# Transformer layer with latent attention, window pooling and gated layer embedding

A Trainium2 kernel in Tile, and a series of changes to it. Each change is traced through the code, then its result is given.

The kernel processes 1152 tokens in three blocks of `TB` = 384, and passes intermediates between phases through DRAM scratch tiles in `sc`. Most fp32 matmul operands are split into an F32R high part by the scalar engine and a low part by the vector or GpSimd engine, and `mm3` adds three products in PSUM. `phase1` projects the inputs, `phase2` forms keys and queries, `attend_prompt` and `attend_samples` do the attention, and `phase5` applies the output projection and the embedding gate. Short dependent steps are written as generators: `later` runs one to its first `yield` and `tick` advances every queued one by a step, so the code order of their instructions is fixed by counting ticks. Reads and writes of a tile are ordered in that code order, and a tag's slots are reused once all accesses to the old tile are done.

## The inputs

The reference program's inputs, by name, type and shape:

~~~text
x_prompt: float32 [1, 1024, 2048]
x_sample: float32 [8, 16, 2048]
cache_ckv: float32 [1, 8, 1024, 256]
cache_krope: float32 [1, 8, 1024, 64]
state_pool: float32 [1, 8, 15, 1024]
p_prompt: float32 [1, 1, 1024, 256]
p_sample: float32 [1, 8, 16, 256]
norm_g: float32 [1, 2048]
w_in: float32 [1, 2048, 3904]
q_norm_g: float32 [1, 512]
w_uq: float32 [1, 512, 1536]
kv_norm_g: float32 [1, 256]
w_ukv: float32 [1, 256, 2048]
q_nope_g: float32 [1, 128]
q_rope_g: float32 [1, 64]
k_nope_g: float32 [1, 128]
k_rope_g: float32 [1, 64]
w_pool: float32 [1, 4, 256, 256]
pool_scale: float32 [1, 1024]
w_out: float32 [1, 2048, 2048]
ple_norm_g: float32 [1, 2048]
w_ple_gate: float32 [1, 2048, 2048]
b_ple_gate: float32 [1, 2048]
w_ple: float32 [1, 256, 2048]
~~~

## The kernel

This version passes the check below. Parts that the changes do not touch are left out, as marked.

~~~python
from contextlib import ExitStack
import concourse.bass as bass
from concourse import mybir
F32 = mybir.dt.float32
F32R = mybir.dt.float32r
I32 = mybir.dt.int32
AF = mybir.ActivationFunctionType
ALU = mybir.AluOpType
AX = mybir.AxisListType
PSUM = bass.MemoryType.PSUM
DRAM = bass.MemoryType.DRAM
D = 2048
SEQ = 1024
NB = 8
NS = 16
NTOK = SEQ + NB * NS
P = 128
KT = D // P
TB = 384
NT = NTOK // TB
HIST = 15
H = 8
DN = 128
DR = 64
QR = 512
KVR = 256
EPS = 1e-6
SCALE = (DN + DR) ** -0.5
NEG = -1e30
RSQRT_SEED = 1597463007.0
WKC = 4
GAINS = (("norm_g", KT), ("ple_norm_g", KT), ("q_norm_g", 4), ("kv_norm_g", 2), ("b_ple_gate", KT), ("pool_scale", 8),
         ("q_nope_g", 1), ("k_nope_g", 1))
class K:
# ... lines 35 to 38 left out
    def later(self, gen):
        if next(gen, self) is not self:
            self.queue.append(gen)
    def tick(self):
        self.queue = [g for g in self.queue if next(g, self) is not self]
    def name(self, s):
        self.n += 1
        return f"{s}_{self.n}"
    def t(self, pool, shape, tag, dt=F32, **kw):
        return pool.tile(shape, dt, tag=tag, name=self.name(tag), **kw)
    def split(self, hi, lo, src, scale=None, eng=None):
        nc = self.nc
        eng = eng or nc.vector
        if scale is None:
            nc.scalar.activation(hi, src, AF.Copy)
            eng.tensor_tensor(lo, src, hi, ALU.subtract)
        else:
            nc.scalar.activation(hi, src, AF.Copy, scale=scale)
            eng.scalar_tensor_tensor(lo, src, scale, hi, ALU.mult, ALU.subtract)
    def mm3(self, out, sh, sl, mh, ml, start, stop):
        mm = self.nc.tensor.matmul
        mm(out, sh, mh, start=start, stop=False)
        mm(out, sl, mh, start=False, stop=False)
        self.last = mm(out, sh, ml, start=False, stop=stop)
    def rsqrt(self, pool, y, v, tag):
        ve = self.nc.vector
        shape = list(y.shape)
        a = self.t(pool, shape, tag + "a")
        ve.tensor_scalar(y.bitcast(I32), v.bitcast(I32), -0.5, RSQRT_SEED, ALU.mult, ALU.add)
        for _ in range(3):
            ve.tensor_tensor(a[:], y, y, ALU.mult)
            ve.scalar_tensor_tensor(a[:], a[:], -0.5, v, ALU.mult, ALU.mult)
            ve.scalar_tensor_tensor(y, a[:], 1.5, y, ALU.add, ALU.mult)
    def spread(self, pool, ps, out, r):
        nc = self.nc
        n = r.shape[1]
        rb = self.t(pool, [P, n, P], "sq")
        nc.vector.tensor_copy(rb[:], r[:].unsqueeze(2).to_broadcast([P, n, P]))
        for j in range(n):
            nc.tensor.transpose(ps[:, j * P:(j + 1) * P], rb[:, j, :], self.ident[:])
        nc.scalar.activation(out[:], ps[:, :n * P], AF.Copy)
def load_w(k, wp, src, chunks=range(KT // WKC), scales=None, bufs=5):
    nc = k.nc
    out = {}
    for c in chunks:
        raw = k.t(wp, [P, WKC, P], "wraw", bufs=3)
        nc.sync.dma_start(raw[:], src[:, c * WKC:(c + 1) * WKC, :])
        hi = k.t(wp, [P, WKC, P], "wh", F32R, bufs=bufs)
        lo = k.t(wp, [P, WKC, P], "wl", F32R, bufs=bufs)
        if scales is None:
            k.split(hi[:], lo[:], raw[:])
        else:
            for j in range(WKC):
                kt = c * WKC + j
                k.split(hi[:, j, :], lo[:, j, :], raw[:, j, :], scales[:, kt:kt + 1])
        out[c] = (hi, lo)
    return out
def project(k, ps, w, xh, xl, kts=range(KT)):
    for i, kt in enumerate(kts):
        hi, lo = w[kt // WKC]
        j = kt % WKC
        k.mm3(ps, hi[:, j, :], lo[:, j, :], xh[:, i, :], xl[:, i, :], i == 0, i == len(kts) - 1)
def phase1(k, sc):
    tc, nc, io = k.tc, k.nc, k.io
    es, left = ExitStack(), ExitStack()
    ap = [left.enter_context(tc.tile_pool(name="p1a", bufs=1, reuse_waits="tile")),
          es.enter_context(tc.tile_pool(name="p1b", bufs=1, side="right", reuse_waits="tile"))]
    wp = es.enter_context(tc.tile_pool(name="p1w", bufs=1, side="right", reuse_waits="tile"))
    rp = es.enter_context(tc.tile_pool(name="p1r", bufs=1, side="right", reuse_waits="tile"))
    mp = es.enter_context(tc.tile_pool(name="p1m", bufs=1, space=PSUM, reuse_waits="tile"))
    xh, xl = zip(*[[k.t(ap[t > 0], [P, KT, TB], f"A{t}{x}", F32R) for x in "hl"] for t in range(NT)])
    R = [k.t(rp, [P, TB], f"R{t}") for t in range(NT)]
    def mm_bank():
        return k.t(mp, [P, 512], "mm", bufs=4)
    def aux_bank():
        return k.t(mp, [P, 512], "aux", bufs=2)
    cts = [("ckv", 20), ("ckv", 21), ("kr", 0)] + [("cq", 16 + i) for i in range(4)]
    cts += [("gp", 8 + i) for i in range(8)] + [("u", i) for i in range(8)]
    def weights(kind, ct):
        if kind != "kr":
            return load_w(k, wp, io["w_in"][ct])
        out = []
        for c in range(KT // WKC):
            raw = k.t(wp, [P, WKC, DR], "wraw", bufs=3)
            nc.sync.dma_start(raw[:], io["w_kr"][:, c * WKC:(c + 1) * WKC, :])
            hl = k.t(wp, [P, WKC, P], "wh", F32R, bufs=5)
            k.split(hl[:, :, :DR], hl[:, :, DR:], raw[:])
            out.append(hl)
        return out
    k.ones = k.t(k.cp, [P, P], "ones")
    nc.vector.memset(k.ones[:], 1.0)
    nc.scalar.activation(k.ones[:], k.ones[:], AF.Copy)
    w0 = {}
    with tc.tile_pool(name="p1x", bufs=1, side="right", reuse_waits="tile") as xp:
        for t in range(NT):
            for a, b in ([(0, 1), (1, 2)] if t == 0 else [(0, 2)]) + [(j, j + 2) for j in range(2, KT, 2)]:
                raw = k.t(xp, [P, 2, TB], "xraw", bufs=8)
                nc.sync.dma_start(raw[:, :b - a, :], io["xT"][t][:, a:b, :])
                if t == 0 and a % WKC == 0:
                    w0.update(load_w(k, wp, io["w_in"][cts[0][1]], [a // WKC]))
                if t == 0 and a == 0:
                    consts(k)
                for i in range(a, b):
                    k.split(xh[t][:, i, :], xl[t][:, i, :], raw[:, i - a, :], k.norm_g[:, i:i + 1])
    nc.sync.dma_start(k.ident[:], io["ident"])
    stats = [(k.t(rp, [P, 3, 4], f"part{t}"), k.t(rp, [P, 3], f"ssq{t}"), k.t(rp, [P, 3], f"inv{t}")) for t in range(NT)]
    def row_factor(xp, t, j):
        part, v, r = stats[t]
        for i in range(4):
            raw = k.t(xp, [P, D // 4], "xnat", bufs=3)
            nc.scalar.dma_start(raw[:], io["xN"][3 * t + j][:, i * D // 4:(i + 1) * D // 4])
            nc.scalar.activation(raw[:], raw[:], AF.Square, accum_out=part[:, j, i:i + 1])
        if j == 2:
            nc.vector.tensor_reduce(v[:], part[:], AX.X, ALU.add)
            nc.vector.tensor_scalar(v[:], v[:], 1.0 / D, EPS, ALU.mult, ALU.add)
            k.rsqrt(xp, r[:], v[:], "rs")
            yield
            yield
            yield
            k.spread(xp, aux_bank(), R[t], r)
    def latent_factor(lp, kind, t, acc):
        yield
        yield
        a = aux_bank()
        for j in range(3):
            nc.tensor.matmul(a[:, j:j + 1], acc[:, j * P:(j + 1) * P], k.ones[:, :1], start=True, stop=True)
        r = stats[t][2]
        v = k.t(lp, [P, 3], "lv")
        s = k.t(lp, [P, 3], "ls")
        nc.vector.tensor_tensor(v[:], r[:], r[:], ALU.mult)
        nc.vector.scalar_tensor_tensor(v[:], a[:, :3], 1.0 / (KVR if kind == "ckv" else QR), v[:], ALU.mult, ALU.mult)
        nc.vector.tensor_scalar_add(v[:], v[:], EPS)
        k.rsqrt(lp, s[:], v[:], "lrs")
        nc.vector.tensor_tensor(s[:], s[:], r[:], ALU.mult)
        yield
        yield
        out = k.t(lp, [P, TB], "srow")
        k.spread(lp, aux_bank(), out, s)
        nc.sync.dma_start(sc["s_" + kind][t][:], out[:])
    def gated(pool, kind, n, t, w):
        ps = mm_bank()
        project(k, ps[:, :TB], w, xh[t], xl[t])
        k.tick()
        ev = k.t(pool, [P, TB], "ev", bufs=3)
        nc.vector.tensor_tensor(ev[:], ps[:, :TB], R[t][:], ALU.mult)
        nc.scalar.activation(ev[:], ev[:], AF.Silu)
        nc.sync.dma_start(sc[kind][t][:, n, :], ev[:])
    with tc.tile_pool(name="p1c", bufs=1, side="right", reuse_waits="tile") as lp:
        kc = k.t(lp, [P, 9, DR], "kc")
        ks = k.t(lp, [P, 9, DR], "ks")
        rope_tables(k, lp, kc, ks, io["k_rope_g2"], 1.0)
        acc = {}
        for i, (kind, ct) in enumerate(cts[:7]):
            w, wn = (w0 if i == 0 else wn), weights(*cts[i + 1])
            for t in range(NT):
                ps = mm_bank()
                if kind == "kr":
                    for kt in range(KT):
                        st = w[kt // WKC][:, kt % WKC, :]
                        nc.tensor.matmul(ps[:, :TB], st, xh[t][:, kt, :], start=kt == 0, stop=False)
                        nc.tensor.matmul(ps[:, :TB], st, xl[t][:, kt, :], start=False, stop=kt == KT - 1)
                    k.tick()
                    k.later(rope_key(k, lp, aux_bank, ps, R[t], kc, ks, t, sc))
                    continue
                project(k, ps[:, :TB], w, xh[t], xl[t])
                k.tick()
                for j in range(6 * i + 2 * t, min(6 * i + 2 * t + 2, 9)):
                    k.later(row_factor(lp, *divmod(j, 3)))
                first = ct in (20, 16)
                last = ct in (21, 19)
                n = ct - (20 if kind == "ckv" else 16)
                ev = k.t(lp, [P, TB], "ev", bufs=3)
                nc.scalar.activation(ev[:], ps[:, :TB], AF.Copy)
                nc.sync.dma_start(sc[kind][t][:, n, :], ev[:])
                if first:
                    acc[t] = k.t(lp, [P, TB], f"acc{t}")
                    nc.vector.tensor_tensor(acc[t][:], ev[:], ev[:], ALU.mult)
                else:
                    sq = k.t(lp, [P, TB], "sq")
                    nc.vector.tensor_tensor(sq[:], ev[:], ev[:], ALU.mult)
                    nc.vector.tensor_tensor(acc[t][:], acc[t][:], sq[:], ALU.add)
                if last:
                    k.later(latent_factor(lp, kind, t, acc[t]))
        for i in range(2):
            w, wn = wn, weights(*cts[8 + i])
            for t in range(NT):
                gated(lp, "gp", i, t, w)
    with tc.tile_pool(name="p1p", bufs=1, side="right", reuse_waits="tile") as pp:
        inv = k.t(pp, [P, 16], "inv")
        nc.sync.dma_start(inv[:], io["inv_cnt"])
        pool = Pool(k, pp, aux_bank, inv, sc)
        late = None
        for i, (kind, ct) in enumerate(cts[9:]):
            w, wn = wn, weights(*(cts[10 + i] if 10 + i < len(cts) else ("gm", 22)))
            for t in range(NT):
                if kind == "gp":
                    gated(pp, kind, ct - 8, t, w)
                    continue
                ps = mm_bank()
                project(k, ps[:, :TB], w, xh[t], xl[t])
# ... lines 239 to 241 left out
                if ct % 2 == 0 and t == 0:
                    pool.weights(ct // 2)
                pool.tile(ct, t, ps, R[t])
                late = (ct // 2, t) if ct % 2 else None
        w, wn = wn, weights("gm", 23)
        for t in range(NT):
            gated(pp, "gm", 0, t, w)
            if t == 0:
                pool.mix(*late)
    gp = es.enter_context(tc.tile_pool(name="p1g", bufs=1, side="right", reuse_waits="tile"))
    for i in range(1, 8):
        w, wn = wn, weights("gm", 23 + i) if i < 7 else None
        for t in range(NT):
            gated(gp, "gm", i, t, w)
            if i == 7 and t == 0:
                left.close()
                yield
    es.close()
    yield
def rope_tables(k, pool, tcos, tsin, gain2, scale):
# ... lines 262 to 266 left out
    for tab, i in ((tcos, 0), (tsin, 1)):
        gb = g[:, i:i + 1, :].to_broadcast([P, 9, DR])
        nc.vector.scalar_tensor_tensor(tab[:], tab[:], float(scale), gb, ALU.mult, ALU.mult)
def rotate(k, out, xn, tmp, c, s, eng):
    h = DR // 2
    eng.tensor_tensor(tmp[..., :h], xn[..., h:], s[..., :h], ALU.mult)
    eng.tensor_tensor(tmp[..., h:], xn[..., :h], s[..., h:], ALU.mult)
    eng.tensor_tensor(xn, xn, c, ALU.mult)
    eng.tensor_tensor(out, xn, tmp, ALU.add)
def rope_key(k, lp, aux_bank, ps, R, kc, ks, t, sc):
    nc = k.nc
    x = k.t(lp, [P, TB], "ev", bufs=3)
# ... lines 279 to 309 left out
class Pool:
    def __init__(self, k, pp, aux_bank, inv, sc):
        self.k, self.pp, self.aux, self.inv, self.sc = k, pp, aux_bank, inv, sc
        self.d = {}
        self.prev = None
    def weights(self, g):
        k, pp = self.k, self.pp
        raw = k.t(pp, [P, 2, 256], "pwraw")
        k.nc.sync.dma_start(raw[:], k.io["w_pool"][g])
        self.wh = k.t(pp, [P, 2, 256], "pwh", F32R)
        self.wl = k.t(pp, [P, 2, 256], "pwl", F32R)
        k.split(self.wh[:], self.wl[:], raw[:])
    def window(self, u, n, out, w, lead=()):
        k, pp, nc = self.k, self.pp, self.k.nc
        L = n + HIST
# ... lines 325 to 393 left out
class Embed:
    def __init__(self, k, es, sc, banks, bufs=2):
        self.k, self.sc, self.banks, self.bufs = k, sc, banks, bufs
        self.at = None
        self.pl = es.enter_context(k.tc.tile_pool(name="p5a", bufs=1, side="right", reuse_waits="tile"))
        self.pp = es.enter_context(k.tc.tile_pool(name="p5p", bufs=1, space=PSUM, reuse_waits="tile"))
    def block(self, t, cts=range(KT), bank=None):
        k, nc, io, pl = self.k, self.k.nc, self.k.io, self.pl
        if t != self.at:
# ... lines 403 to 421 left out
class Shared:
    def __init__(self, k):
        self.left = ExitStack()
        pl = self.left.enter_context(k.tc.tile_pool(name="mid", bufs=1, reuse_waits="tile"))
        self.wkh = k.t(pl, [P, 2, H * DN], "wkh", F32R)
        self.wkl = k.t(pl, [P, 2, H * DN], "wkl", F32R)
    def late(self, k, es):
        pr = es.enter_context(k.tc.tile_pool(name="midr", bufs=1, side="right", reuse_waits="tile"))
        NQ = H * NS
# ... lines 431 to 436 left out
def phase2(k, sc, sh, fill):
    tc, nc, io = k.tc, k.nc, k.io
    NQ = H * NS
    es = ExitStack()
    pl = es.enter_context(tc.tile_pool(name="p2a", bufs=1, reuse_waits="tile"))
    def bank(tag):
        return k.t(pp, [P, 512], tag, bufs=5 if tag == "pb" else 2)
# ... lines 444 to 447 left out
    def latent(nm, j, n, g, sfx="", bufs=2):
        t, cols = blk(j)
        pool = pl if nm == "ckv" and not sfx else pq
        raw = k.t(pool, [P, n, P], "raw" + nm + sfx, bufs=bufs if nm == "ckv" else 1)
        s = k.t(pl, [P, P], "srow", bufs=2)
        nc.sync.dma_start(raw[:], sc[nm][t][:, :, cols])
        nc.sync.dma_start(s[:], sc["s_" + nm][t][:, cols])
        for i in range(n):
            nc.vector.scalar_tensor_tensor(raw[:, i, :], raw[:, i, :], g[:, i:i + 1], s[:], ALU.mult, ALU.mult)
        hi = k.t(pool, [P, n, P], nm + "h" + sfx, F32R, bufs=bufs)
        lo = k.t(pool, [P, n, P], nm + "l" + sfx, F32R, bufs=bufs)
        k.split(hi[:], lo[:], raw[:])
        if nm == "ckv":
            nc.sync.dma_start(io["ckvT"][t][:, :, cols], raw[:])
        return hi, lo, raw
# ... lines 463 to 522 left out
    def queries(j):
        ch, cl, _ = cq[j]
        qn = k.t(pw, [P, H, DN + DR], "qn", bufs=2)
        for g in range(4):
            ps = bank("pb")
            for rt in range(4):
                k.mm3(ps[:, :TB], ch[:, rt, :], cl[:, rt, :], wq[g][0][:, rt, :], wq[g][1][:, rt, :], rt == 0, rt == 3)
            nc.scalar.activation(qn[:, 2 * g:2 * g + 2, :], ps[:, :TB].rearrange("p (h d) -> p h d", h=2), AF.Copy)
        r, rr = inv_norms(qn[:, :, :DN], qn[:, :, DN:])
        halves(qn[:, :, :DN], r)
        qr = k.t(pw, [P, H, DR], "qr", bufs=2)
        nc.vector.tensor_tensor(qr[:], qn[:, :, DN:], rr, ALU.mult)
        tmp = k.t(pw, [P, H, DR], "qtmp")
        rotate(k, qr[:], qr[:], tmp[:], qc[:, j:j + 1, :].to_broadcast([P, H, DR]),
               qs[:, j:j + 1, :].to_broadcast([P, H, DR]), nc.vector)
        return j, qn, qr
    def queries_out(j, qn):
        pos = slice(j * P, (j + 1) * P)
        qT = k.t(pw, [P, H, P], "T", bufs=2)
        for c in range(2):
            a = bank("pt")
            for i in range(4):
                nc.tensor.transpose(a[:, i * P:(i + 1) * P], qn[:, 4 * c + i, :DN], k.ident[:])
            nc.scalar.activation(qT[:, 4 * c:4 * c + 4, :], a[:].rearrange("p (h d) -> p h d", h=4), AF.Copy, scale=gqk[:])
        if j < 8:
            nc.sync.dma_start(sc["qT"][:, :, pos].rearrange("h p q -> p h q"), qT[:])
        return qT
    def rotary_out(j, qr):
        pos = slice(j * P, (j + 1) * P)
        rT = k.t(pw, [P, 4, P], "rT")
        a = bank("pt")
        for i in range(4):
            nc.tensor.transpose(a[:, i * P:(i + 1) * P], qr[:, 2 * i:2 * i + 2, :].rearrange("p h d -> p (h d)"), k.ident[:])
        nc.vector.tensor_copy(rT[:], a[:].rearrange("p (h d) -> p h d", h=4))
        nc.sync.dma_start(sc["qrT"][:, :, pos].rearrange("(a h) p q -> (h p) a q", h=2), rT[:])
    def hl(tag, shape, src):
        hi, lo = k.t(pw, shape, tag + "h", F32R), k.t(pw, shape, tag + "l", F32R)
        k.split(hi[:], lo[:], src)
        return hi, lo
    def latent_queries(g, q):
        w = hl("sw", [P, 4, KVR], raw_w([P, 4, KVR], io["w_kT"][:, 4 * g:4 * g + 4, :])[:])
        for rt in range(2):
            ps = k.t(pp, [P, 4, P], "pb", bufs=5)
            rs = slice(rt * P, (rt + 1) * P)
            for i in range(4):
                k.mm3(ps[:, i, :], w[0][:, i, rs], w[1][:, i, rs], q[0][:, i, :], q[1][:, i, :], True, True)
            for i in range(4):
                hs = slice((4 * g + i) * NS, (4 * g + i + 1) * NS)
                nc.vector.tensor_copy(sh.qp[:, rt, :, hs], ps[:, i, :].rearrange("p (b s) -> p b s", b=NB))
    def own_keys(c8):
        ch, cl, craw = c8
        mask = k.t(pw, [P, NB], "mask")
        nc.sync.dma_start(mask[:], io["own"])
        a = bank("pt")
        for rt in range(2):
            nc.tensor.transpose(a[:, rt * P:(rt + 1) * P], craw[:, rt, :], k.ident[:])
        k.split(sh.cnw[0][:, :KVR], sh.cnw[1][:, :KVR], a[:, :KVR])
        kraw = raw_w([P, P], sc["krT2"][NT - 1][:, TB - P:])
        kst = k.t(pw, [P, P], "kst", F32R)
        nc.scalar.activation(kst[:], kraw[:], AF.Copy)
        nc.vector.tensor_tensor(kst[DR:, :], kraw[DR:, :], kst[DR:, :], ALU.subtract)
        v = k.t(pw, [P, H], "v1", bufs=2)
        r = k.t(pw, [P, H], "r1", bufs=2)
        for c in range(2):
            ps = bank("pb")
            sl = slice(c * 512, (c + 1) * 512)
            for rt in range(2):
                k.mm3(ps[:], ch[:, rt, :], cl[:, rt, :], wk[0][:, rt, sl], wk[1][:, rt, sl], rt == 0, rt == 1)
            sq = k.t(pw, [P, 4, DN], "sq")
            nc.scalar.activation(sq[:], ps[:].rearrange("p (h d) -> p h d", h=4), AF.Square)
            nc.vector.tensor_reduce(v[:, 4 * c:4 * c + 4], sq[:], AX.X, ALU.add)
        nc.vector.tensor_scalar(v[:], v[:], 1.0 / DN, EPS, ALU.mult, ALU.add)
        k.rsqrt(pw, r[:], v[:], "rs")
        for c in range(2):
            bs = slice(4 * c, 4 * c + 4)
            q = hl("sw", [P, 2, 4, NQ], sh.qp[:, :, bs, :])
            qr = hl("sq", [P, 4 * NQ], sh.qr[:, bs, :].rearrange("p b q -> p (b q)"))
            ps, ro = bank("pb"), bank("pb")
            for rt in range(2):
                k.mm3(ps[:], ch[:, rt, :], cl[:, rt, :], *[x[:, rt, :, :].rearrange("p b q -> p (b q)") for x in q],
                      rt == 0, rt == 1)
            nc.tensor.matmul(ro[:], kst[:], qr[0][:], start=True, stop=False)
            nc.tensor.matmul(ro[:], kst[:], qr[1][:], start=False, stop=True)
            for i in range(4):
                nc.vector.tensor_tensor(sh.lnew[:, 4 * c + i, :].rearrange("p (h s) -> p h s", s=NS),
                                        ps[:, i * NQ:(i + 1) * NQ].rearrange("p (h s) -> p h s", s=NS),
                                        r[:].unsqueeze(2).to_broadcast([P, H, NS]), ALU.mult)
            lv = sh.lnew[:, bs, :].rearrange("p b q -> p (b q)")
            nc.vector.tensor_tensor(lv, lv, ro[:], ALU.add)
        nc.vector.tensor_tensor(sh.lnew[:], sh.lnew[:], mask[:].unsqueeze(2).to_broadcast([P, NB, NQ]), ALU.add)
    def rotary8():
# ... lines 614 to 616 left out
        for h in range(H):
            nc.gpsimd.tensor_copy(sh.qr[:, :, h * NS:(h + 1) * NS], raw[:, h, :].rearrange("p (b s) -> p b s", b=NB))
    yield
    pp = es.enter_context(tc.tile_pool(name="p2p", bufs=1, space=PSUM, reuse_waits="tile"))
    pq = es.enter_context(tc.tile_pool(name="p2c", bufs=1, reuse_waits="tile"))
    pw = es.enter_context(tc.tile_pool(name="p2b", bufs=1, reuse_waits="tile"))
    cq = {8: latent("cq", 8, 4, k.q_norm_g)}
    wq = [(k.t(pq, [P, 4, TB], f"wqh{g}", F32R), k.t(pq, [P, 4, TB], f"wql{g}", F32R)) for g in range(4)]
    for g in range(4):
        for i in range(2):
            sl = slice(2 * i, 2 * i + 2)
            k.split(wq[g][0][:, sl, :], wq[g][1][:, sl, :], raw_w([P, 2, TB], io["w_uq"][g][:, sl, :])[:])
    ckv[8] = latent("ckv", 8, 2, k.kv_norm_g, "8", 1)
    qc = k.t(pq, [P, 9, DR], "qc")
    qs = k.t(pq, [P, 9, DR], "qs")
    rope_tables(k, pq, qc, qs, io["q_rope_g2"], SCALE)
    def key_steps(j):
        kp = keys(j)
        yield
        keys_out(*kp)
    def query_steps(j):
        _, qn, qr = queries(j)
        yield
        yield
        qT = queries_out(j, qn)
        if j == 8:
            q8.extend(hl(("sq", "q8")[g], [P, 4, P], qT[:, 4 * g:4 * g + 4, :]) for g in range(2))
        yield
        yield
        rotary_out(j, qr)
        if j == 8:
            rotary8()
    def run(gen):
        k.tick()
        k.later(gen)
    q8 = []
    k.later(key_steps(0))
    run(key_steps(1))
    run(query_steps(8))
    cq[0] = latent("cq", 0, 4, k.q_norm_g)
    run(query_steps(0))
    cq[1] = latent("cq", 1, 4, k.q_norm_g)
    run(query_steps(1))
    fill()
    for j in range(2, 8):
        ckv[j], cq[j] = latent("ckv", j, 2, k.kv_norm_g), latent("cq", j, 4, k.q_norm_g)
        run(key_steps(j))
        if j < 4:
            latent_queries(j - 2, q8[j - 2])
        if j == 4:
            own_keys(ckv[8])
        run(query_steps(j))
    yield
    while k.queue:
        k.tick()
    es.close()
    yield
def out_units(k, pl, pp, wp, sc):
    nc, io = k.nc, k.io
    mix = [(k.t(pl, [P, 8, TB], f"M{t}h", F32R), k.t(pl, [P, 8, TB], f"M{t}l", F32R)) for t in range(NT)]
    def fill(t, cs):
        for c in cs:
            raw = k.t(pl, [P, TB], "mraw", bufs=6)
            nc.sync.dma_start(raw[:], sc["mixp"][t][:, c, :])
            k.split(mix[t][0][:, c, :], mix[t][1][:, c, :], raw[:], eng=(nc.gpsimd, nc.vector)[c % 2])
    state = {"last": False}
    def units():
        w = load_w(k, wp, io["w_out"][0], range(2), bufs=4)
        for ct in range(KT):
            wn = load_w(k, wp, io["w_out"][ct + 1], range(2), bufs=4) if ct + 1 < KT else None
            for t in range(NT):
                ps = k.t(pp, [P, 1024], "s", bufs=2) if state["last"] else k.t(pp, [P, 512], "f")
                project(k, ps[:, :TB], w, *mix[t], range(8))
                h = k.t(pl, [P, TB], "fev", bufs=2)
                nc.sync.dma_start(h[:], io["xT"][t][:, ct, :])
                nc.vector.tensor_tensor(h[:], ps[:, :TB], h[:], ALU.add)
                nc.sync.dma_start(sc["hp"][t][:, ct, :], h[:])
                yield
            w = wn
    return fill, units(), state
def attend_prompt(k, sc):
    tc, nc, io = k.tc, k.nc, k.io
    es, left = ExitStack(), ExitStack()
    pl = left.enter_context(tc.tile_pool(name="p3a", bufs=1, reuse_waits="tile"))
    HW = 512
    krh = k.t(pl, [P, SEQ], "krh", F32R)
    krl = k.t(pl, [P, SEQ], "krl", F32R)
    def rope_keys():
        for t in range(NT):
            n = min(TB, SEQ - t * TB)
            raw = k.t(pl, [P, HW], "raw", bufs=4)
            nc.sync.dma_start(raw[:, :n], sc["krT2"][t][:, :n])
            sl = slice(t * TB, t * TB + n)
            k.split(krh[:, sl], krl[:, sl], raw[:, :n], eng=nc.gpsimd)
    def load(h, f):
        cols = slice(f * HW, (f + 1) * HW)
        eng = nc.gpsimd
        def pair(tag, src, shape):
            raw = k.t(pl, shape, "raw", bufs=4)
            nc.sync.dma_start(raw[:], src)
            hi = k.t(pl, shape, tag + "h", F32R, bufs=3)
            lo = k.t(pl, shape, tag + "l", F32R, bufs=3)
            k.split(hi[:], lo[:], raw[:], eng=eng)
            return hi, lo
        q = pair("q", sc["qT"][h][:, cols], [P, HW])
        kk = pair("k", sc["kT"][h][:, cols], [P, HW])
        raw = k.t(pl, [P, HW], "raw", bufs=4)
        for i in range(2):
            nc.sync.dma_start(raw[i * DR:(i + 1) * DR, :], sc["qrT"][h][:, cols])
        st = k.t(pl, [P, HW], "stk", F32R, bufs=3)
        nc.scalar.activation(st[:], raw[:], AF.Copy)
        eng.tensor_tensor(st[DR:, :], raw[DR:, :], st[DR:, :], ALU.subtract)
        v = pair("v", sc["v"][h][:, f * 4:(f + 1) * 4, :], [P, 4, DN])
        return q, kk, st, v
    class Head:
        def __init__(self, h, first):
            self.h = h
            self.parts = [first]
            self.pts = {}
            self.gate = k.t(wl, [P, SEQ], "gate")
            self.out = k.t(wl, [P, SEQ], "out")
            for t in range(NT):
# ... lines 739 to 761 left out
        def turn(self, j, e):
            qq = slice((j % 2) * P, (j % 2 + 1) * P)
            for c in range(0, j + 1, 4):
                n = min(4, j + 1 - c)
                if (j // 2, c) not in self.pts:
                    self.pts[j // 2, c] = [k.t(wl, [P, 4, 256], f"pt{x}", F32R, bufs=3) for x in "hl"]
                pth, ptl = self.pts[j // 2, c]
                tp = k.t(pp, [P, 4, P], "t", bufs=2)
                for x in range(n):
                    nc.tensor.transpose(tp[:, x, :], e[:, (c + x) * P:(c + x + 1) * P], k.ident[:])
                nc.scalar.activation(pth[:, :n, qq], tp[:, :n, :], AF.Copy)
                nc.vector.tensor_tensor(ptl[:, :n, qq], tp[:, :n, :], pth[:, :n, qq], ALU.subtract)
        def values(self, i):
            o = k.t(pp, [P, 256], "o", bufs=1)
            last = 2 * i + 1
            for kt in range(last + 1):
                vh, vl = self.parts[kt // 4][3]
                pth, ptl = self.pts[i, kt // 4 * 4]
                qq = slice(P if kt == last else 0, 256)
                x = kt % 4
                k.mm3(o[:, qq], vh[:, x, :], vl[:, x, :], pth[:, x, qq], ptl[:, x, qq], kt == 0, kt == last)
            w = slice(i * 256, (i + 1) * 256)
            nc.vector.tensor_tensor(self.out[:, w], o[:], self.gate[:, w], ALU.mult)
            if i == 3:
                for t in range(NT):
                    n = min(TB, SEQ - t * TB)
                    nc.sync.dma_start(sc["mixm"][t][:, self.h, :n], self.out[:, t * TB:t * TB + n])
    part = load(0, 0)
    rope_keys()
    yield
    wp = es.enter_context(tc.tile_pool(name="w", bufs=1, side="right", reuse_waits="tile"))
    fs = ExitStack()
    fp = fs.enter_context(tc.tile_pool(name="p3f", bufs=1, side="right", reuse_waits="tile"))
    pp = fs.enter_context(tc.tile_pool(name="p3p", bufs=1, space=PSUM, reuse_waits="tile"))
    wl = left.enter_context(tc.tile_pool(name="p3b", bufs=1, reuse_waits="tile"))
    fill, units, state = out_units(k, fp, pp, wp, sc)
    late = None
    for h in range(H):
        hd = Head(h, part)
        for j in range(8):
            e = hd.scores(j)
            if h == 0 and j < 6:
                fill(j // 2, range(j % 2 * 4, j % 2 * 4 + 4))
            if late:
                late[0].values(late[1])
                late = None
            if j == 0:
                hd.parts.append(load(h, 1))
            if j == 4 and h + 1 < H:
                part = load(h + 1, 0)
            if j > (2 if h == 0 else 4 if h == H - 1 else 1):
                next(units, None)
            hd.turn(j, e)
            if j % 2:
                late = hd, j // 2
    late[0].values(late[1])
    left.close()
    yield wp
    state["last"] = True
    for _ in units:
        pass
    fs.close()
    yield
    es.close()
    yield
def blk(j):
    t, o = divmod(j, TB // P)
    return t, slice(o * P, (o + 1) * P)
def attend_samples(k, sc, sh, between, fill):
    tc, nc, io = k.tc, k.nc, k.io
    es = ExitStack()
    bp = es.enter_context(tc.tile_pool(name="p4w", bufs=1, side="right", reuse_waits="tile"))
    kp = tc.tile_pool(name="p4k", bufs=1, reuse_waits="tile")
    kb = kp.__enter__()
    pp = es.enter_context(tc.tile_pool(name="p4p", bufs=1, space=PSUM, reuse_waits="tile"))
    NQ = H * NS
    NK = 9
    HK = 4
    KW = 448
    wkh, wkl, qp, qr, lnew, cnw = sh.wkh, sh.wkl, sh.qp, sh.qr, sh.lnew, sh.cnw
    def heads(a):
        return a.rearrange("p (h s) -> p h s", s=NS)
    def queries(b):
        m = m3[b % 2]
        k.split(m[0][:, :, P:], m[1][:, :, P:], qp[:, :, b, :])
        qhl = k.t(kb, [P, 2 * NQ], "qhl", F32R, bufs=2)
        k.split(qhl[:, :NQ], qhl[:, NQ:], qr[:, b, :])
        return m, qhl
# ... lines 850 to 863 left out
    def scores(b, f, l, q, ch, cl, ks):
# ... lines 865 to 887 left out
        for j in range(HK):
            nc.vector.tensor_tensor(heads(l[:, f * HK + j, :]), heads(ls[:, j, :NQ]),
                                    r[:, j, :].unsqueeze(2).to_broadcast([P, H, NS]), ALU.mult)
        lv = l[:, f * HK:(f + 1) * HK, :]
        eng = nc.vector if b == NB - 1 and f else nc.gpsimd
        eng.tensor_tensor(lv, lv, ls[:, :, NQ:2 * NQ], ALU.add)
        eng.tensor_tensor(lv, lv, ls[:, :, 2 * NQ:], ALU.add)
    def weigh(b, l):
        ns = []
        for f in range(2):
            raw = k.t(bp, [P, HK, KVR], "raw", bufs=2)
            nc.sync.dma_start(raw[:], io["cache_n"][b][:, f * HK:(f + 1) * HK, :])
            n = cn[(2 * b + f) % 3]
            k.split(n[0][:, :, :KVR], n[1][:, :, :KVR], raw[:], eng=nc.gpsimd)
            ns.append(n)
        mx = k.t(bp, [P, NQ], "mx")
        nc.vector.tensor_reduce(mx[:], l[:].rearrange("p k q -> p q k"), AX.X, ALU.max)
        a = k.t(pp, [P, P], "aux")
        nc.tensor.transpose(a[:], mx[:], k.ident[:])
        m = k.t(bp, [P, 1], "m")
        nc.vector.tensor_reduce(m[:], a[:], AX.X, ALU.max)
        mb = k.t(bp, [P, P], "mb")
        nc.vector.tensor_copy(mb[:], m[:].to_broadcast([P, P]))
        a = k.t(pp, [P, 1, P], "aux")
        nc.tensor.transpose(a[:, 0, :], mb[:], k.ident[:])
        eh = k.t(bp, [P, NK, NQ], "eh", F32R)
        el = k.t(bp, [P, NK, NQ], "el", F32R)
        for c in range(0, NK, 3):
            lc = l[:, c:c + 3, :]
            nc.vector.tensor_tensor(lc, lc, a[:].to_broadcast([P, 3, NQ]), ALU.subtract)
            nc.scalar.activation(lc, lc, AF.Exp)
            k.split(eh[:, c:c + 3, :], el[:, c:c + 3, :], lc)
        o = k.t(pp, [P, KVR + 2], "aux")
        for j in range(NK):
            mh, ml = [x[:, j % HK, :] for x in ns[j // HK]] if j < 8 else [x[:] for x in cnw]
            k.mm3(o[:], eh[:, j, :], el[:, j, :], mh, ml, j == 0, j == NK - 1)
        rs = k.t(bp, [P, 1], "rsum")
        nc.vector.reciprocal(rs[:], o[:, KVR:KVR + 1])
        on = k.t(bp, [P, KVR], "on")
        nc.vector.tensor_scalar_mul(on[:], o[:, :KVR], rs[:])
        a = k.t(pp, [P, 2, P], "aux")
        for rt in range(2):
            nc.tensor.transpose(a[:, rt, :], on[:, rt * P:(rt + 1) * P], k.ident[:])
        for rt in range(2):
            nc.vector.tensor_copy(pv[:, rt, :, b, :], heads(a[:, rt, :]))
    first = keys(0, 0)
    pv = k.t(bp, [P, 2, H, NB, NS], "pv")
    m3 = [[k.t(kb, [P, 2, P + NQ], f"m3{x}{i}", F32R) for x in "hl"] for i in range(2)]
    for i in range(2):
        nc.vector.tensor_copy(m3[i][0][:, :, :P], wkh[:, :, 2 * KW:])
        nc.vector.tensor_copy(m3[i][1][:, :, :P], wkl[:, :, 2 * KW:])
    cn = [[k.t(bp, [P, HK, KVR + 2], f"cn{x}{i}", F32R) for x in "hl"] for i in range(3)]
    for pair in cn:
        for tl, v in zip(pair, (1.0, 0.0)):
            nc.scalar.activation(tl[:, :, KVR:], k.ones[:, :2 * HK].rearrange("p (a b) -> p a b", b=2), AF.Copy, scale=v)
    pend = None
    for b in range(NB):
        q = queries(b)
        l = k.t(bp, [P, NK, NQ], "l", bufs=2)
        for f in range(2):
            scores(b, f, l, q, *(keys(b, f) if b + f else first))
            if f == 0 and pend:
                weigh(*pend)
        between(b)
        nc.gpsimd.tensor_copy(l[:, 8, :], lnew[:, b, :])
        pend = (b, l)
    kp.__exit__(None, None, None)
    yield
    weigh(*pend)
    with tc.issue_after(sh.last.ins):
        fill(lambda: k.t(pp, [P, 3, 512], "k", bufs=2)[:, 0, :])
    gate = k.t(bp, [P, H, P], "gate")
    nc.sync.dma_start(gate[:], sc["gm"][NT - 1][:, :, TB - P:])
    for g in range(4):
        raw = k.t(bp, [P, 2, 2 * DN], "raw", bufs=2)
        nc.sync.dma_start(raw[:], io["w_kv"][:, :, 1024 + g * 256:1280 + g * 256])
        wvh = k.t(bp, [P, 2, 2 * DN], "wvh", F32R, bufs=3)
        wvl = k.t(bp, [P, 2, 2 * DN], "wvl", F32R, bufs=3)
        k.split(wvh[:], wvl[:], raw[:])
        ps = k.t(pp, [P, 3, 512], "k", bufs=2)[:, 0, :2 * P].rearrange("p (a q) -> p a q", a=2)
        for i in range(2):
            h = 2 * g + i
            hs = slice(i * DN, (i + 1) * DN)
            ph = k.t(bp, [P, 2, NB * NS], "ph", F32R, bufs=2)
            pl_ = k.t(bp, [P, 2, NB * NS], "pl", F32R, bufs=2)
            k.split(ph[:], pl_[:], pv[:, :, h, :, :].rearrange("p r b s -> p r (b s)"))
            for rt in range(2):
                k.mm3(ps[:, i, :], wvh[:, rt, hs], wvl[:, rt, hs], ph[:, rt, :], pl_[:, rt, :], rt == 0, rt == 1)
        gs = gate[:, 2 * g:2 * g + 2, :]
        nc.vector.tensor_tensor(gs, ps, gs, ALU.mult)
        nc.sync.dma_start(sc["mixm"][NT - 1][:, 2 * g:2 * g + 2, TB - P:], gs)
    es.close()
    yield
def phase5(k, sc, wp):
    tc, nc, io = k.tc, k.nc, k.io
    es = ExitStack()
    ep = es.enter_context(tc.tile_pool(name="p6e", bufs=1, reuse_waits="tile"))
    ms = ExitStack()
    mp = ms.enter_context(tc.tile_pool(name="p6m", bufs=1, reuse_waits="tile"))
    def bank():
        return k.t(pp, [P, 512], "mm", bufs=7)
    def ev():
        return k.t(ep, [P, TB], "ev", bufs=5)
    def block(pool, t, tag, n):
        return k.t(pool, [P, n, TB], f"{tag}{t}h", F32R), k.t(pool, [P, n, TB], f"{tag}{t}l", F32R)
    def fill(b, c, src):
        raw = ev()
        nc.sync.dma_start(raw[:], src)
        k.split(b[0][:, c, :], b[1][:, c, :], raw[:])
    mix = [block(mp, t, "M", KT // 2) for t in range(NT)]
    for t in range(NT):
        for c in range(KT // 2):
            fill(mix[t], c, sc["mixm"][t][:, c, :])
    yield
    pp = es.enter_context(tc.tile_pool(name="p6p", bufs=1, space=PSUM, reuse_waits="tile"))
    ap = es.enter_context(tc.tile_pool(name="p6a", bufs=1, side="right", reuse_waits="tile"))
# ... lines 1004 to 1006 left out
    def w_out(ct):
        return load_w(k, wp, io["w_out"][ct], (2, 3), bufs=4)
    def w_gate(ct):
        return load_w(k, wp, io["w_ple_gate"][ct], scales=k.ple_norm_g, bufs=4)
    w = w_out(0)
    for ct in range(KT):
        wn = w_out(ct + 1) if ct + 1 < KT else None
        for t in range(NT):
# ... lines 1015 to 1025 left out
            else:
                sq = k.t(ep, [P, TB], "sq")
                nc.scalar.activation(sq[:], h[:], AF.Square)
                nc.gpsimd.tensor_tensor(acc[t][:], acc[t][:], sq[:], ALU.add)
        w = wn
    ms.close()
    w = w_gate(0)
    lp = es.enter_context(tc.tile_pool(name="p6l", bufs=1, reuse_waits="tile"))
    res.append(block(lp, NT - 1, "A", KT))
    for c in range(KT):
        fill(res[-1], c, sc["h"][:, c, :])
    R = acc
    for t in range(NT):
        a = k.t(pp, [P, 512], "aux")
        for j in range(3):
            nc.tensor.matmul(a[:, j:j + 1], acc[t][:, j * P:(j + 1) * P], k.ones[:, :1], start=True, stop=True)
        v = k.t(ep, [P, 3], "v", bufs=2)
        r = k.t(ep, [P, 3], "r", bufs=2)
        nc.vector.tensor_scalar(v[:], a[:, :3], 1.0 / D, EPS, ALU.mult, ALU.add)
        k.rsqrt(ep, r[:], v[:], "rs")
        k.spread(ep, k.t(pp, [P, 512], "aux"), R[t], r)
    for ct in range(KT):
        wn = w_gate(ct + 1) if ct + 1 < KT else None
        for t in range(NT):
            hi, lo = res[t]
            ps = bank()
            project(k, ps[:, :TB], w, hi, lo)
            e, g = ev(), ev()
            nc.sync.dma_start(e[:], sc["ple"][t][:, ct, :])
            h = ev()
            nc.gpsimd.tensor_tensor(h[:], hi[:, ct, :], lo[:, ct, :], ALU.add)
            nc.vector.tensor_tensor(g[:], ps[:, :TB], R[t][:], ALU.mult)
            nc.scalar.activation(g[:], g[:], AF.Sigmoid, bias=k.b_ple_gate[:, ct:ct + 1])
            nc.vector.tensor_tensor(g[:], g[:], e[:], ALU.mult)
            nc.vector.tensor_tensor(g[:], g[:], h[:], ALU.add)
            nc.sync.dma_start(io["yT"][ct][:, t, :], g[:])
        w = wn
    es.close()
    yield
def scratch(dp, k):
    sc = {}
    for n, w in (("ckv", 2), ("cq", 4), ("gp", 8), ("gm", 8), ("mixp", 8), ("mixm", 8), ("hp", KT), ("ple", KT)):
        sc[n] = [k.t(dp, [P, w, TB], f"{n}{t}") for t in range(NT)]
    for n in ("s_ckv", "s_cq", "krT2"):
        sc[n] = [k.t(dp, [P, TB], f"{n}{t}") for t in range(NT)]
    sc["h"] = k.t(dp, [P, KT, TB], "h2")
    sc["kT"] = k.t(dp, [H, DN, SEQ], "kT")
    sc["v"] = k.t(dp, [H, P, 8, DN], "v")
    sc["qT"] = k.t(dp, [H, DN, SEQ], "qT")
    sc["qrT"] = k.t(dp, [H, DR, NTOK], "qrT")
    return sc
def layer(tc, io):
    k = K(tc, io)
    with tc.tile_pool(name="dram", bufs=1, space=DRAM) as dp, tc.tile_pool(name="const", bufs=1) as cp:
# ... lines 1080 to 1108 left out
def layouts(np, i):
# ... lines 1110 to 1122 left out
    def cols(a):
        return c(a.reshape(-1, P).T)
# ... lines 1125 to 1142 left out
    pos = np.concatenate([np.arange(SEQ), np.tile(np.arange(1024, 1024 + NS), NB)]).astype(np.float32)
# ... lines 1144 to 1148 left out
    o["inv_cnt"] = np.tile(np.float32(1) / np.arange(1, 17, dtype=np.float32), (P, 1))
# ... lines 1150 to 1152 left out
_OUTS = {"yT": (KT, P, NT, TB), "ckvT": (NT, P, 2, TB), "krope": (P, 9, DR), "npool": (8, P, 9, HIST)}
# ... lines 1154 to 1163 left out
def kernel(**inputs):
# ... lines 1165 to 1170 left out
    io = {n: nc.dram_tensor(n, a.shape, F32, kind="ExternalInput").ap() for n, a in arrays.items()}
    for n, s in _OUTS.items():
        io[n] = nc.dram_tensor(n, s, F32, kind="ExternalOutput").ap()
# ... lines 1174 to 1178 left out
~~~

## The check

Each version is built for the chip and then run in the instruction-level simulator with its race detector on. The run must end, and the outputs must be finite and agree with the reference within bounds. A version can fail by a data race (a PSUM bank conflict among them), a semaphore race, a deadlock, NaN or inf, wrong values, a read of memory that it has not written, or a refusal by the build. The simulator fills memory that was never written with NaN and refuses most reads of bytes that still belong to an earlier tile. Tile gives a tile its slot at its first write; tiles of one tag take their slots in the order in which the code first writes them, while other ready work may be reordered; a deadlock over slots is found when the kernel is built.

## Change 1, to the kernel above

~~~diff
--- before.py
+++ after.py
@@ -132,7 +132,7 @@
     with tc.tile_pool(name="p1x", bufs=1, side="right", reuse_waits="tile") as xp:
         for t in range(NT):
             for a, b in ([(0, 1), (1, 2)] if t == 0 else [(0, 2)]) + [(j, j + 2) for j in range(2, KT, 2)]:
-                raw = k.t(xp, [P, 2, TB], "xraw", bufs=8)
+                raw = k.t(xp, [P, 2, TB], "xraw", bufs=4)
                 nc.sync.dma_start(raw[:, :b - a, :], io["xT"][t][:, a:b, :])
                 if t == 0 and a % WKC == 0:
                     w0.update(load_w(k, wp, io["w_in"][cts[0][1]], [a // WKC]))
@@ -637,7 +637,8 @@
     def query_steps(j):
         _, qn, qr = queries(j)
         yield
-        yield
+        if j != 8:
+            yield
         qT = queries_out(j, qn)
         if j == 8:
             q8.extend(hl(("sq", "q8")[g], [P, 4, P], qT[:, 4 * g:4 * g + 4, :]) for g in range(2))
@@ -658,11 +659,12 @@
     cq[1] = latent("cq", 1, 4, k.q_norm_g)
     run(query_steps(1))
     fill()
+    latent_queries(0, q8[0])
     for j in range(2, 8):
         ckv[j], cq[j] = latent("ckv", j, 2, k.kv_norm_g), latent("cq", j, 4, k.q_norm_g)
         run(key_steps(j))
-        if j < 4:
-            latent_queries(j - 2, q8[j - 2])
+        if j == 2:
+            latent_queries(1, q8[1])
         if j == 4:
             own_keys(ckv[8])
         run(query_steps(j))
@@ -809,7 +811,7 @@
                 hd.parts.append(load(h, 1))
             if j == 4 and h + 1 < H:
                 part = load(h + 1, 0)
-            if j > (2 if h == 0 else 4 if h == H - 1 else 1):
+            if j > (1 if h == 0 else 4 if h >= H - 2 else 1):
                 next(units, None)
             hd.turn(j, e)
             if j % 2:
~~~

The change halves the `xraw` buffers, brings `queries_out(8)` one tick forward, moves both `latent_queries` calls earlier, and alters at which steps of `attend_prompt` the `units` generator advances. Two things are to be checked: whether `q8[0]` exists when `latent_queries(0, q8[0])` is called, and whether `fill` has written all eight chunks of each `mix[t]` before the `units` step that projects from it.

`run` calls `k.tick()` and then `k.later(gen)`, which runs a generator to its first `yield`. `query_steps(8)` stops after `queries(8)`. The tick inside `run(query_steps(0))` resumes it, skips the conditional `yield`, and runs `queries_out(j, qn)` and `q8.extend(...)`, which takes both pairs. `run(query_steps(1))` still follows, so `q8[0]` exists when `latent_queries(0, q8[0])` is called.

In head 0 `fill(j // 2, range(j % 2 * 4, j % 2 * 4 + 4))` writes chunks 0 to 3 of `mix[2]` at j = 4 and chunks 4 to 7 at j = 5. With `j > 1` the first `next(units, None)` comes at j = 2, and each call handles one `t`: `mix[0]` at j = 2, `mix[1]` at j = 3, `mix[2]` at j = 4. The first two are complete by then.

At j = 4 `project(k, ps[:, :TB], w, *mix[t], range(8))` reads all eight chunks of `M2h`. Chunks 4 to 7 are first written one step later in the code, so the read has no write to wait for and meets bytes this tile has not written.

Verdict: it reads memory that it has not written, or goes out of bounds.

Result: the version read memory that it had not written, or went out of bounds.

~~~text
RuntimeError: Attempt to read data for sbuf tensor M2h_2114_12944 (id: 1673) accessed memory that's potentially conflicting with
  - wvh_2095_12867 (line 48, 
~~~

## Change 2, to the kernel above

~~~diff
--- before.py
+++ after.py
@@ -132,7 +132,7 @@
     with tc.tile_pool(name="p1x", bufs=1, side="right", reuse_waits="tile") as xp:
         for t in range(NT):
             for a, b in ([(0, 1), (1, 2)] if t == 0 else [(0, 2)]) + [(j, j + 2) for j in range(2, KT, 2)]:
-                raw = k.t(xp, [P, 2, TB], "xraw", bufs=8)
+                raw = k.t(xp, [P, 2, TB], "xraw", bufs=4)
                 nc.sync.dma_start(raw[:, :b - a, :], io["xT"][t][:, a:b, :])
                 if t == 0 and a % WKC == 0:
                     w0.update(load_w(k, wp, io["w_in"][cts[0][1]], [a // WKC]))
@@ -146,7 +146,7 @@
         part, v, r = stats[t]
         for i in range(4):
             raw = k.t(xp, [P, D // 4], "xnat", bufs=3)
-            nc.scalar.dma_start(raw[:], io["xN"][3 * t + j][:, i * D // 4:(i + 1) * D // 4])
+            nc.sync.dma_start(raw[:], io["xN"][3 * t + j][:, i * D // 4:(i + 1) * D // 4])
             nc.scalar.activation(raw[:], raw[:], AF.Square, accum_out=part[:, j, i:i + 1])
         if j == 2:
             nc.vector.tensor_reduce(v[:], part[:], AX.X, ALU.add)
@@ -154,27 +154,20 @@
             k.rsqrt(xp, r[:], v[:], "rs")
             yield
             yield
-            yield
             k.spread(xp, aux_bank(), R[t], r)
     def latent_factor(lp, kind, t, acc):
         yield
-        yield
         a = aux_bank()
-        for j in range(3):
-            nc.tensor.matmul(a[:, j:j + 1], acc[:, j * P:(j + 1) * P], k.ones[:, :1], start=True, stop=True)
-        r = stats[t][2]
-        v = k.t(lp, [P, 3], "lv")
-        s = k.t(lp, [P, 3], "ls")
-        nc.vector.tensor_tensor(v[:], r[:], r[:], ALU.mult)
-        nc.vector.scalar_tensor_tensor(v[:], a[:, :3], 1.0 / (KVR if kind == "ckv" else QR), v[:], ALU.mult, ALU.mult)
+        nc.tensor.matmul(a[:, :TB], k.ones[:], acc[:], start=True, stop=True)
+        v = k.t(lp, [P, TB], "v")
+        s = k.t(lp, [P, TB], "s")
+        nc.vector.tensor_tensor(v[:], R[t][:], R[t][:], ALU.mult)
+        nc.vector.scalar_tensor_tensor(v[:], a[:, :TB], 1.0 / (KVR if kind == "ckv" else QR), v[:],
+                                       ALU.mult, ALU.mult)
         nc.vector.tensor_scalar_add(v[:], v[:], EPS)
-        k.rsqrt(lp, s[:], v[:], "lrs")
-        nc.vector.tensor_tensor(s[:], s[:], r[:], ALU.mult)
-        yield
-        yield
-        out = k.t(lp, [P, TB], "srow")
-        k.spread(lp, aux_bank(), out, s)
-        nc.sync.dma_start(sc["s_" + kind][t][:], out[:])
+        k.rsqrt(lp, s[:], v[:], "rs")
+        nc.vector.tensor_tensor(s[:], s[:], R[t][:], ALU.mult)
+        nc.sync.dma_start(sc["s_" + kind][t][:], s[:])
     def gated(pool, kind, n, t, w):
         ps = mm_bank()
         project(k, ps[:, :TB], w, xh[t], xl[t])
@@ -219,10 +212,9 @@
                     nc.vector.tensor_tensor(acc[t][:], acc[t][:], sq[:], ALU.add)
                 if last:
                     k.later(latent_factor(lp, kind, t, acc[t]))
-        for i in range(2):
-            w, wn = wn, weights(*cts[8 + i])
-            for t in range(NT):
-                gated(lp, "gp", i, t, w)
+        w, wn = wn, weights(*cts[8])
+        for t in range(NT):
+            gated(lp, "gp", 0, t, w)
     with tc.tile_pool(name="p1p", bufs=1, side="right", reuse_waits="tile") as pp:
         inv = k.t(pp, [P, 16], "inv")
         nc.sync.dma_start(inv[:], io["inv_cnt"])
@@ -637,7 +629,8 @@
     def query_steps(j):
         _, qn, qr = queries(j)
         yield
-        yield
+        if j != 8:
+            yield
         qT = queries_out(j, qn)
         if j == 8:
             q8.extend(hl(("sq", "q8")[g], [P, 4, P], qT[:, 4 * g:4 * g + 4, :]) for g in range(2))
@@ -658,11 +651,12 @@
     cq[1] = latent("cq", 1, 4, k.q_norm_g)
     run(query_steps(1))
     fill()
+    latent_queries(0, q8[0])
     for j in range(2, 8):
         ckv[j], cq[j] = latent("ckv", j, 2, k.kv_norm_g), latent("cq", j, 4, k.q_norm_g)
         run(key_steps(j))
-        if j < 4:
-            latent_queries(j - 2, q8[j - 2])
+        if j == 2:
+            latent_queries(1, q8[1])
         if j == 4:
             own_keys(ckv[8])
         run(query_steps(j))
@@ -679,13 +673,12 @@
             raw = k.t(pl, [P, TB], "mraw", bufs=6)
             nc.sync.dma_start(raw[:], sc["mixp"][t][:, c, :])
             k.split(mix[t][0][:, c, :], mix[t][1][:, c, :], raw[:], eng=(nc.gpsimd, nc.vector)[c % 2])
-    state = {"last": False}
     def units():
         w = load_w(k, wp, io["w_out"][0], range(2), bufs=4)
         for ct in range(KT):
             wn = load_w(k, wp, io["w_out"][ct + 1], range(2), bufs=4) if ct + 1 < KT else None
             for t in range(NT):
-                ps = k.t(pp, [P, 1024], "s", bufs=2) if state["last"] else k.t(pp, [P, 512], "f")
+                ps = k.t(pp, [P, 512], "f", bufs=1)
                 project(k, ps[:, :TB], w, *mix[t], range(8))
                 h = k.t(pl, [P, TB], "fev", bufs=2)
                 nc.sync.dma_start(h[:], io["xT"][t][:, ct, :])
@@ -693,7 +686,7 @@
                 nc.sync.dma_start(sc["hp"][t][:, ct, :], h[:])
                 yield
             w = wn
-    return fill, units(), state
+    return fill, units()
 def attend_prompt(k, sc):
     tc, nc, io = k.tc, k.nc, k.io
     es, left = ExitStack(), ExitStack()
@@ -794,7 +787,7 @@
     fp = fs.enter_context(tc.tile_pool(name="p3f", bufs=1, side="right", reuse_waits="tile"))
     pp = fs.enter_context(tc.tile_pool(name="p3p", bufs=1, space=PSUM, reuse_waits="tile"))
     wl = left.enter_context(tc.tile_pool(name="p3b", bufs=1, reuse_waits="tile"))
-    fill, units, state = out_units(k, fp, pp, wp, sc)
+    fill, units = out_units(k, fp, pp, wp, sc)
     late = None
     for h in range(H):
         hd = Head(h, part)
@@ -809,7 +802,7 @@
                 hd.parts.append(load(h, 1))
             if j == 4 and h + 1 < H:
                 part = load(h + 1, 0)
-            if j > (2 if h == 0 else 4 if h == H - 1 else 1):
+            if j > (2 if h == 0 else 3 if h == H - 1 else 1):
                 next(units, None)
             hd.turn(j, e)
             if j % 2:
@@ -817,7 +810,6 @@
     late[0].values(late[1])
     left.close()
     yield wp
-    state["last"] = True
     for _ in units:
         pass
     fs.close()
~~~

The change computes latent factors from `R[t]` with a full `ones` matmul, shortens the first `gp` loop to one block, and adjusts buffers, DMA queues and schedules elsewhere. Two things are to be checked: whether `R[t]` is written before `latent_factor` reads it, and whether each `gp` block is computed once, with `w` holding that block's own weights, across both loops.

The first loop ticks once per (i, t); number these steps from 0. The `row_factor` calls with `j == 2` are queued at steps 1, 2 and 4, and two yields put `k.spread(xp, aux_bank(), R[t], r)` in the ticks of steps 3, 4 and 6. The first `latent_factor` for each `t` is queued in step 3 + t and reads `R[t]` in the tick of step 4 + t. For t = 2 both fall in step 6, where the earlier-queued `row_factor` runs first. `R[t]` is always written first.

The `gp` entries are `cts[7]` to `cts[14]`, with ct 8 to 15. The shortened loop projects block 0 with the weights of `cts[7]` and leaves `wn` holding those of `cts[8]`, ct 9. The next loop starts at `cts[9]`, ct 10, so `gated(pp, kind, ct - 8, t, w)` writes block 2 from ct 9's weights.

Blocks 0 and 2 to 7 are written. Block 1 of `sc["gp"][t]`, 128 × 384 floats, is not, and loading it, in lines left out, gives NaN. Block 2's wrong weights are a second fault, but its values are finite and show only when outputs are compared.

Verdict: it produces NaN or inf.

Result: the version produced NaN or inf.

~~~text
NonfiniteError: gp0_7_66 has 49152 nan elements, 100%
~~~

## Change 3, to the kernel above

~~~diff
--- before.py
+++ after.py
@@ -146,7 +146,7 @@
         part, v, r = stats[t]
         for i in range(4):
             raw = k.t(xp, [P, D // 4], "xnat", bufs=3)
-            nc.scalar.dma_start(raw[:], io["xN"][3 * t + j][:, i * D // 4:(i + 1) * D // 4])
+            nc.sync.dma_start(raw[:], io["xN"][3 * t + j][:, i * D // 4:(i + 1) * D // 4])
             nc.scalar.activation(raw[:], raw[:], AF.Square, accum_out=part[:, j, i:i + 1])
         if j == 2:
             nc.vector.tensor_reduce(v[:], part[:], AX.X, ALU.add)
@@ -154,27 +154,20 @@
             k.rsqrt(xp, r[:], v[:], "rs")
             yield
             yield
-            yield
             k.spread(xp, aux_bank(), R[t], r)
     def latent_factor(lp, kind, t, acc):
         yield
-        yield
         a = aux_bank()
-        for j in range(3):
-            nc.tensor.matmul(a[:, j:j + 1], acc[:, j * P:(j + 1) * P], k.ones[:, :1], start=True, stop=True)
-        r = stats[t][2]
-        v = k.t(lp, [P, 3], "lv")
-        s = k.t(lp, [P, 3], "ls")
-        nc.vector.tensor_tensor(v[:], r[:], r[:], ALU.mult)
-        nc.vector.scalar_tensor_tensor(v[:], a[:, :3], 1.0 / (KVR if kind == "ckv" else QR), v[:], ALU.mult, ALU.mult)
+        nc.tensor.matmul(a[:, :TB], k.ones[:], acc[:], start=True, stop=True)
+        v = k.t(lp, [P, TB], "v")
+        s = k.t(lp, [P, TB], "s")
+        nc.vector.tensor_tensor(v[:], R[t][:], R[t][:], ALU.mult)
+        nc.vector.scalar_tensor_tensor(v[:], a[:, :TB], 1.0 / (KVR if kind == "ckv" else QR), v[:],
+                                       ALU.mult, ALU.mult)
         nc.vector.tensor_scalar_add(v[:], v[:], EPS)
-        k.rsqrt(lp, s[:], v[:], "lrs")
-        nc.vector.tensor_tensor(s[:], s[:], r[:], ALU.mult)
-        yield
-        yield
-        out = k.t(lp, [P, TB], "srow")
-        k.spread(lp, aux_bank(), out, s)
-        nc.sync.dma_start(sc["s_" + kind][t][:], out[:])
+        k.rsqrt(lp, s[:], v[:], "rs")
+        nc.vector.tensor_tensor(s[:], s[:], R[t][:], ALU.mult)
+        nc.sync.dma_start(sc["s_" + kind][t][:], s[:])
     def gated(pool, kind, n, t, w):
         ps = mm_bank()
         project(k, ps[:, :TB], w, xh[t], xl[t])
@@ -219,17 +212,16 @@
                     nc.vector.tensor_tensor(acc[t][:], acc[t][:], sq[:], ALU.add)
                 if last:
                     k.later(latent_factor(lp, kind, t, acc[t]))
-        for i in range(2):
-            w, wn = wn, weights(*cts[8 + i])
-            for t in range(NT):
-                gated(lp, "gp", i, t, w)
+        w, wn = wn, weights(*cts[8])
+        for t in range(NT):
+            gated(lp, "gp", 0, t, w)
     with tc.tile_pool(name="p1p", bufs=1, side="right", reuse_waits="tile") as pp:
         inv = k.t(pp, [P, 16], "inv")
         nc.sync.dma_start(inv[:], io["inv_cnt"])
         pool = Pool(k, pp, aux_bank, inv, sc)
         late = None
-        for i, (kind, ct) in enumerate(cts[9:]):
-            w, wn = wn, weights(*(cts[10 + i] if 10 + i < len(cts) else ("gm", 22)))
+        for i, (kind, ct) in enumerate(cts[8:]):
+            w, wn = wn, weights(*(cts[9 + i] if 9 + i < len(cts) else ("gm", 22)))
             for t in range(NT):
                 if kind == "gp":
                     gated(pp, kind, ct - 8, t, w)
~~~

The change computes latent factors from `R[t]` with a full `ones` matmul, drops some yields, loads `xN` through the sync queue, and moves the second `gp` block into the `p1p` loop. Two things are to be checked: whether `R[t]` is written before `latent_factor` reads it, and whether `w` in the loop over `cts[8:]` holds the weights of the block being projected.

The first loop ticks once per (i, t); number these steps from 0. `row_factor` with `j == 2` is queued at steps 1, 2 and 4, and after two yields `k.spread(xp, aux_bank(), R[t], r)` runs in the ticks of steps 3, 4 and 6. The `ckv` `latent_factor` for `t` is queued in step 3 + t and reads `R[t]` in the tick of step 4 + t. For t = 2 both run in step 6, the `row_factor` earlier in the queue. The last `cq` one, queued in step 20, finishes in the first `gated` tick, while `lp` is open. The `ones` matmul gives every partition the same column sums, matching the rows that `spread` repeats.

`cts` has 23 entries. After block 0, `wn` holds `cts[8]`, ct 9. Trip i of the new loop handles `cts[8 + i]` and loads `cts[9 + i]` for the next trip, so `w` always belongs to the entry in hand, and `ct - 8` starts at 1. At i = 14 the index is 23, so `("gm", 22)` is loaded, as `gated(pp, "gm", 0, t, w)` needs.

Verdict: it passes the check.

Result: the version passed the check.

## Change 4, to the kernel above

~~~diff
--- before.py
+++ after.py
@@ -132,7 +132,7 @@
     with tc.tile_pool(name="p1x", bufs=1, side="right", reuse_waits="tile") as xp:
         for t in range(NT):
             for a, b in ([(0, 1), (1, 2)] if t == 0 else [(0, 2)]) + [(j, j + 2) for j in range(2, KT, 2)]:
-                raw = k.t(xp, [P, 2, TB], "xraw", bufs=8)
+                raw = k.t(xp, [P, 2, TB], "xraw", bufs=4)
                 nc.sync.dma_start(raw[:, :b - a, :], io["xT"][t][:, a:b, :])
                 if t == 0 and a % WKC == 0:
                     w0.update(load_w(k, wp, io["w_in"][cts[0][1]], [a // WKC]))
@@ -637,7 +637,8 @@
     def query_steps(j):
         _, qn, qr = queries(j)
         yield
-        yield
+        if j != 8:
+            yield
         qT = queries_out(j, qn)
         if j == 8:
             q8.extend(hl(("sq", "q8")[g], [P, 4, P], qT[:, 4 * g:4 * g + 4, :]) for g in range(2))
@@ -658,11 +659,12 @@
     cq[1] = latent("cq", 1, 4, k.q_norm_g)
     run(query_steps(1))
     fill()
+    latent_queries(0, q8[0])
     for j in range(2, 8):
         ckv[j], cq[j] = latent("ckv", j, 2, k.kv_norm_g), latent("cq", j, 4, k.q_norm_g)
         run(key_steps(j))
-        if j < 4:
-            latent_queries(j - 2, q8[j - 2])
+        if j == 2:
+            latent_queries(1, q8[1])
         if j == 4:
             own_keys(ckv[8])
         run(query_steps(j))
@@ -679,13 +681,12 @@
             raw = k.t(pl, [P, TB], "mraw", bufs=6)
             nc.sync.dma_start(raw[:], sc["mixp"][t][:, c, :])
             k.split(mix[t][0][:, c, :], mix[t][1][:, c, :], raw[:], eng=(nc.gpsimd, nc.vector)[c % 2])
-    state = {"last": False}
     def units():
         w = load_w(k, wp, io["w_out"][0], range(2), bufs=4)
         for ct in range(KT):
             wn = load_w(k, wp, io["w_out"][ct + 1], range(2), bufs=4) if ct + 1 < KT else None
             for t in range(NT):
-                ps = k.t(pp, [P, 1024], "s", bufs=2) if state["last"] else k.t(pp, [P, 512], "f")
+                ps = k.t(pp, [P, 512], "f", bufs=1)
                 project(k, ps[:, :TB], w, *mix[t], range(8))
                 h = k.t(pl, [P, TB], "fev", bufs=2)
                 nc.sync.dma_start(h[:], io["xT"][t][:, ct, :])
@@ -693,7 +694,7 @@
                 nc.sync.dma_start(sc["hp"][t][:, ct, :], h[:])
                 yield
             w = wn
-    return fill, units(), state
+    return fill, units()
 def attend_prompt(k, sc):
     tc, nc, io = k.tc, k.nc, k.io
     es, left = ExitStack(), ExitStack()
@@ -794,7 +795,7 @@
     fp = fs.enter_context(tc.tile_pool(name="p3f", bufs=1, side="right", reuse_waits="tile"))
     pp = fs.enter_context(tc.tile_pool(name="p3p", bufs=1, space=PSUM, reuse_waits="tile"))
     wl = left.enter_context(tc.tile_pool(name="p3b", bufs=1, reuse_waits="tile"))
-    fill, units, state = out_units(k, fp, pp, wp, sc)
+    fill, units = out_units(k, fp, pp, wp, sc)
     late = None
     for h in range(H):
         hd = Head(h, part)
@@ -809,7 +810,7 @@
                 hd.parts.append(load(h, 1))
             if j == 4 and h + 1 < H:
                 part = load(h + 1, 0)
-            if j > (2 if h == 0 else 4 if h == H - 1 else 1):
+            if j > (2 if h == 0 else 3 if h == H - 1 else 1):
                 next(units, None)
             hd.turn(j, e)
             if j % 2:
@@ -817,7 +818,6 @@
     late[0].values(late[1])
     left.close()
     yield wp
-    state["last"] = True
     for _ in units:
         pass
     fs.close()
~~~

The change halves the `xraw` buffers, runs `queries_out(8)` and `latent_queries` earlier, keeps every `units` projection in the one-buffer PSUM tag `f`, and advances `units` once more in the last head. Two things are to be checked: whether `q8[0]` exists when `latent_queries(0, q8[0])` is called, and whether each `f` tile can be released before the next one is written.

`later` runs a generator to its first `yield`, so `query_steps(8)` stops after `queries(8)`. The tick in `run(query_steps(0))` resumes it, and with the conditional `yield` skipped it runs `queries_out(j, qn)` and `q8.extend(...)`, which takes both pairs at once. `run(query_steps(1))` and `fill()` come next, then `latent_queries(0, q8[0])`. Both entries exist there and at j = 2.

Each `f` tile is [128, 512] fp32, 2 KiB per partition, which is one bank in the Trainium skill's page "PSUM — Partial Sum Buffer". Inside one `units` step `project` writes it, and `nc.vector.tensor_tensor(h[:], ps[:, :TB], h[:], ALU.add)` is its only reader, before the `yield`. That add needs this step's matmuls and its own `xT` load into `fev`; a `fev` slot frees after an earlier step's store. Nothing in a step waits on a later one, so the single slot is released before the next write.

The heads make 5 + 6 × 6 + 4 = 45 of the 48 steps. The last 3 run before `fs.close()`. In head 0 `mix[2]` is projected at j = 5, after `fill` has written its last chunks. Each `xraw` tile is read only by the splits of its own trip, so four slots suffice.

Verdict: it passes the check.

Result: the version passed the check.
